# A change to a kernel

A Trainium2 kernel in Tile. Each change is traced through the code before it is run; then its result is given, and at the end why.

## The inputs

From the reference program:

~~~python
D_MODEL = 1024
BATCH = 1
SEQ = 512
DEPTH = 2
CHUNK = 64
Q_BLOCK = 128
N_MIXERS = 2
MEM_LEN = 256
MEM_WIDTH = D_MODEL // 4
MEM_HEADS = 4
MEM_HEAD_DIM = MEM_WIDTH // MEM_HEADS
TOKEN_WIDTH = D_MODEL - MEM_WIDTH
MIX_WIDTH = TOKEN_WIDTH + MEM_WIDTH
DIFF_HEAD_DIM = 64
DIFF_HEADS = TOKEN_WIDTH // (2 * DIFF_HEAD_DIM)
DIFF_PROJ = 3 * TOKEN_WIDTH + MEM_WIDTH
GLA_HEADS = 4
GLA_V_DIM = TOKEN_WIDTH // GLA_HEADS
GLA_K_DIM = GLA_V_DIM // 2
GLA_GATE_RANK = 16
GLA_GATE_TAU = 16.0
GLA_PROJ = 2 * GLA_HEADS * GLA_K_DIM + 2 * TOKEN_WIDTH + GLA_GATE_RANK + MEM_WIDTH
REL_BUCKETS = 32
REL_MAX_DIST = 128
D_FF = ((8 * D_MODEL // 3 + 127) // 128) * 128
CONV_WIDTH = 3
EPS = 1e-6
N_DIFF_LAYERS = (DEPTH + N_MIXERS - 1) // N_MIXERS
N_GLA_LAYERS = DEPTH // N_MIXERS
kernel_name = 'hybrid_diffattn_gla_memxattn_convffn'
_drawn_inputs = setup_inputs
def setup_inputs(seed: int = 0) -> dict:
    key = jax.random.key(seed)
    ks = jax.random.split(key, 21)
    f32 = jnp.float32
    def nrm(k, shape, scale):
        return jax.random.normal(k, shape, f32) * scale
    def gain(k, shape):
        return 1.0 + 0.05 * jax.random.normal(k, shape, f32)
    return {
        'x': nrm(ks[0], (BATCH, SEQ, D_MODEL), 1.0),
        'mem': nrm(ks[1], (BATCH, MEM_LEN, D_MODEL), 1.0),
        'rel_bias': nrm(ks[2], (REL_BUCKETS, DIFF_HEADS), 0.5),
        'attn_norm': gain(ks[3], (DEPTH, D_MODEL)),
        'ffn_norm': gain(ks[4], (DEPTH, D_MODEL)),
        'mem_norm': gain(ks[5], (DEPTH, D_MODEL)),
        'w_in_diff': nrm(ks[6], (N_DIFF_LAYERS, D_MODEL, DIFF_PROJ), D_MODEL ** -0.5),
        'diff_qk_norm': gain(ks[7], (N_DIFF_LAYERS, 2, DIFF_HEAD_DIM)),
        'diff_lambda': nrm(ks[8], (N_DIFF_LAYERS, 4, DIFF_HEAD_DIM), 0.1),
        'diff_out_norm': gain(ks[9], (N_DIFF_LAYERS, 2 * DIFF_HEAD_DIM)),
        'w_in_gla': nrm(ks[10], (N_GLA_LAYERS, D_MODEL, GLA_PROJ), D_MODEL ** -0.5),
        'gla_gate_w': nrm(ks[11], (N_GLA_LAYERS, GLA_GATE_RANK, GLA_HEADS * GLA_K_DIM), GLA_GATE_RANK ** -0.5),
        'gla_gate_b': nrm(ks[12], (N_GLA_LAYERS, GLA_HEADS * GLA_K_DIM), 0.1),
        'gla_out_norm': gain(ks[13], (N_GLA_LAYERS, GLA_V_DIM)),
        'w_mem_kv': nrm(ks[14], (DEPTH, D_MODEL, 2 * MEM_WIDTH), D_MODEL ** -0.5),
        'mem_qk_norm': gain(ks[15], (DEPTH, 2, MEM_HEAD_DIM)),
        'w_out': nrm(ks[16], (DEPTH, MIX_WIDTH, D_MODEL), MIX_WIDTH ** -0.5),
        'w_up': nrm(ks[17], (DEPTH, D_MODEL, 2 * D_FF), D_MODEL ** -0.5),
        'conv_w': nrm(ks[18], (DEPTH, CONV_WIDTH, 2 * D_FF), CONV_WIDTH ** -0.5),
        'conv_b': nrm(ks[19], (DEPTH, 2 * D_FF), 0.02),
        'w_down': nrm(ks[20], (DEPTH, D_FF, D_MODEL), D_FF ** -0.5),
    }
def setup_inputs(seed=0):
    import zlib
    import numpy as np
    out = dict(_drawn_inputs(seed))
    spreads = {}
    factors = {'mem_norm': 8.0,
     'gla_gate_b': 3.493,
     'gla_out_norm': 12.316,
     'mem_qk_norm': 8.0,
     'conv_b': 2.956}
    for name, (base, spread) in spreads.items():
        noise = np.random.default_rng([zlib.crc32(name.encode()), seed]).standard_normal(out[name].shape)
        drawn = base * np.exp(spread * noise) if base else spread * noise
        out[name] = __import__('jax').numpy.asarray(drawn.astype(out[name].dtype))
    for name, factor in factors.items():
        out[name] = (out[name] * factor).astype(out[name].dtype)
    return out
~~~

## The kernel

This version passes the check below. Parts that the changes do not touch are left out, as marked.

~~~python
import math
from bisect import bisect
from collections import deque
from contextlib import ExitStack
from itertools import cycle
import concourse.bass as bass
import concourse.tile as tile
from concourse import mybir
from concourse._compat import with_exitstack
F32 = mybir.dt.float32
F32R = mybir.dt.float32r
I32 = mybir.dt.int32
AF = mybir.ActivationFunctionType
ALU = mybir.AluOpType
AX = mybir.AxisListType
PSUM = bass.MemoryType.PSUM
DRAM = bass.MemoryType.DRAM
D = 1024
S = 512
KT = D // 128
NB = S // 128
MEM = 256
DFF = 2816
NJ = 2 * DFF // 128
EPS = 1e-6
LAM_INIT = 0.8 - 0.6 * math.exp(-0.3 * 0)
WTILE = 1024
HALVES = (6, 5)
XS = 36
WB = 6
TOGETHER = (((0, 2), (0, 0)), ((0, 3),), ((0, 1), (1, 1)), ((1, 2), (1, 0)), ((1, 3),))
NT = 3 * len(TOGETHER)
VNAMES = ('v0', 'v0', 'v2')
SCRIPT = """
    17.75 P0 3.9
    L0 M1 a3 3.4 P1 5.05 a0 0.97
    1.94 a1 T0
    L2 M3 a2 3.57
    T1 4.86 N2 V0 T2 N3 V1 12.33
    L4 P2 4.55 P3 1.62 V2 T3 2.27 T4
    L5 M6 s0 V3 b1 2.6 V4 1.3 T5 1.3
    L7 M8 3.5 T6 F0 3.64 b0
    V5 T7 8.42 V6 s1 N5 N4 F1
    L9 V7 P4 b2 4.45 T8 T9 s2 3.0
    L10 V8 3.55 X P5 q0
    L11 b3 V9 T10 4.2
    L12 F2 V10 s3 T11 3.8 q1 k0
    L13 3.15 l0 V11 T12 3.65
    L14 F3 t0 3.3 V12 T13 t1 l1 3.9 T14 l2 t2 2.3 O k1 t3 s4 l3 v0 t4 V13 V14 t6 t5 1.3 t7 F4 v1 s5 F5 6.15 ! 4.55
"""
ORDER = (('v', 0), ('qk', 1), ('kv', 0), ('qk', 2), ('vm', 2), ('kv', 1))
GLA = ("""
    3.25 g q0 2.0
    z0
    z1
    z2 3.9
    z3 1.95 q1 6.7 E
""", """
    l0 6.85 t0 t3
    l1
    d0 13.05 t2 t1 t5 t7 t4 22.0 p0 9.85 k0
    s0
    d1 S0 t6 a0 v0 v1 a1 S1 p1 o0 o1
    s1 r0 a2 k1
    d2 a3 p2 8.85 S2 0.75 o2 S3 G0 k2 o3 r1
    s2 a4 6.5 a5 S4 2.6 G1 S5
    d3 p3 o4 1.95 f0 0.65 o5 14.95 f1 r2
    s3 f2 a6 G2 1.95 k3 X 3.9 S6 a7 o6 1.0 f3 S7 o7 r3 13.25 G3 f4 f5
""")
K8 = tuple(range(KT))
C4 = tuple(range(4))
PASS = ([[(0, (0, 1, 2)), (1, (0, 1, 2)), (2, (0, 1, 2)), (3, (0, 1, 2))],
         [(0, (3, 4, 6, 7, 5)), (1, (3, 4, 6, 7, 5)), (2, (3, 4, 6, 7, 5)), (3, (3, 4, 6, 7, 5))]],
        [[(0, (0, 1, 2, 6, 7)), (1, (0, 1, 2, 6, 7)), (2, (0, 1, 2, 6, 7)), (3, (0, 1, 2))],
         [(0, (3, 4, 5)), (1, (3, 4, 5)), (2, (3, 4, 5)), (3, (6, 7, 3, 4, 5))]])
def _pieces():
    plan = []
    def piece(key, name, i, ks, *ranges):
        plan.append((key, name, i, ks, ranges))
    for l in range(2):
        if l == 0:
            w = "w_in_diff"
            piece(("qk", 0), w, 0, K8, (0, 256), (768, 1024))
            for key in ORDER:
                if key[0] == "qk":
                    p = key[1]
                    piece(key, w, 0, K8, (256 * p, 256 * p + 256), (768 + 256 * p, 1024 + 256 * p))
                elif key[0] == "kv":
                    piece(key, "w_mem_kv", key[1], K8, (0, 512))
                elif key[0] == "vm":
                    p = key[1]
                    piece(key, w, 0, K8, (1536 + 256 * p, 1792 + 256 * p), (2304, 2560))
                else:
                    p = key[1]
                    piece(key, w, 0, K8, (1536 + 256 * p, 2048 + 256 * p))
        else:
            w = "w_in_gla"
            piece(("gm", 1), w, 0, K8, (2304, 2576))
# ... lines 99 to 113 left out
def _blocks():
    out = []
    for key, name, i, ks, ranges in _pieces():
        w = sum(b - a for a, b in ranges)
        step = WTILE // w
        out.append([(name, i, ks[j:j + step], ranges, w) for j in range(0, len(ks), step)])
    return out
class Filler:
    def __init__(self):
        self.q = deque()
        self.credit = 0.0
    def add(self, cost, fn):
        self.q.append((cost, fn))
    def mark(self, name):
        self.q.append((0.0, name))
    def _pop(self):
        cost, fn = self.q.popleft()
        if isinstance(fn, str):
            return fn
        fn()
        self.credit -= cost
        return None
    def fill(self, us):
        self.credit = min(self.credit, 0.0) + us
        while self.q and (self.credit > 0 or isinstance(self.q[0][1], str)):
            self._pop()
    def need(self, name):
        if any(fn == name for _, fn in self.q):
            credit = self.credit
            while self._pop() != name:
                pass
            self.credit = credit
    def flush(self):
        while self.q:
            self._pop()
        self.credit = 0.0
@with_exitstack
def trunk(ctx, tc, head_d, x_t, mem_t, wpack, cols_a_d, cols_d, conv_d, gate_d, rel_bias, diff_lambda, consts, onehot, out):
    nc = tc.nc
    mm = nc.tensor.matmul
    V, A, G = nc.vector, nc.scalar, nc.gpsimd
    perm = ctx.enter_context(tc.tile_pool(name="perm", bufs=1))
    xs = ctx.enter_context(tc.tile_pool(name="xs", bufs=1))
    wp = ctx.enter_context(tc.tile_pool(name="wp", bufs=2))
    cp = ctx.enter_context(tc.tile_pool(name="cp", bufs=4))
    ps = ctx.enter_context(tc.tile_pool(name="ps", bufs=2, space=PSUM))
    dr = ctx.enter_context(tc.tile_pool(name="dr", bufs=1, space=DRAM))
    ctx.enter_context(tc.manual_schedule(engines={mybir.EngineType.PE}))
    def bank(tag):
        return ps.tile([128, 512], F32, name=f"ps_{tag}", tag=tag)
    def xtile():
        return xs.tile([128, S], F32, name="xt", tag="xs", bufs=XS)
    def split_tiles(pool=None, tag="xs", bufs=XS):
        pool = pool or xs
        return (pool.tile([128, S], F32R, name=tag + "h", tag=tag, bufs=bufs),
                pool.tile([128, S], F32R, name=tag + "l", tag=tag, bufs=bufs))
    def small(name, bufs=None):
        return cp.tile([128, 16], F32, name=name, tag=name, bufs=bufs)
    def blk(b, w=128):
        return slice(w * b, w * b + w)
    C = perm.tile([128, 536], F32, name="C")[:, :512]
    ident = C[:, 0:128]
    MP, MF = C[:, 128:256].bitcast(I32), C[:, 256:384].bitcast(I32)
    eps = perm.tile([128, 1], F32, name="eps")
    V.memset(eps, EPS)
    def transpose(dst, src):
        n = src.shape[0]
        nc.tensor.transpose(dst, src, ident[:n, :n])
    def tables(name):
        tc.keep_in_program_order(A.preload_act_table_set(name))
    def newton(v, y, t):
        V.tensor_mul(t, y, y)
        V.scalar_tensor_tensor(t, t, -0.5, v, op0=ALU.mult, op1=ALU.mult)
        V.scalar_tensor_tensor(y, t, 1.5, y, op0=ALU.add, op1=ALU.mult)
    def rsqrt(src, n, inv, on_dve=False, y=None, later=False):
        v, t = small("rs_v")[:, :n], small("rs_t")[:, :n]
        y = small("rs_y")[:, :n] if y is None else y
        V.tensor_scalar(v, src, inv, EPS, op0=ALU.mult, op1=ALU.add)
        if on_dve:
            V.tensor_scalar(t.bitcast(I32), v.bitcast(I32), 1, None, op0=ALU.logical_shift_right)
            V.tensor_scalar(y.bitcast(I32), t.bitcast(I32), -1.0, 1597463007.0, op0=ALU.mult, op1=ALU.add)
            newton(v, y, t)
            newton(v, y, t)
        else:
            A.activation(y, src, AF.Ln, scale=inv, bias=eps)
            A.activation(y, y, AF.Exp, scale=-0.5)
        if later:
# ... lines 201 to 204 left out
    at = [0]
    def split_weights(c, raw, hi, lo, pin=False):
        ins = A.copy(hi[:, c], raw[:, c])
        if pin:
            tc.keep_in_program_order(ins)
        V.tensor_sub(lo[:, c], raw[:, c], hi[:, c].bitcast(F32))
    def raw_tile():
        return wp.tile([128, WTILE], F32, name="raw", tag="raw", bufs=3)
    def load_raw(raw, n):
        nc.sync.dma_start(raw[:, :n], wpack[at[0], :, :n])
        at[0] += 1
        return raw
# ... lines 217 to 219 left out
    def ahead():
        while len(raw_q) < 3 and done[0] + len(raw_q) < len(order):
            _, n, w = order[done[0] + len(raw_q)]
            raw_q.append(load_raw(raw_tile(), n * w))
    def make_block(raws=None):
        i, n, w = order[done[0]]
        if raws is None:
            ahead()
            raw = raw_q.popleft()
        else:
            raw = raws.pop(0)
        done[0] += 1
        while len(made) <= i:
            made.append([])
        hi, lo = (wp.tile([128, WTILE], F32R, name=t, tag=t, bufs=WB) for t in ("whi", "wlo"))
# ... lines 235 to 239 left out
    def weights(key, by_block=False):
        i = used[0]
        assert plan[i][0] == key, (plan[i][0], key)
        limit = first_of[i] + WB if by_block else first_of[min(i + 2, len(plan))]
        while done[0] < min(max(limit, first_of[i + 1]), len(order)):
            make_block()
        used[0] += 1
        parts, made[i] = made[i], None
        return parts
    def freed(i, k):
        if k in [sum(len(b[2]) for b in blocks[i][:j + 1]) - 1 for j in range(len(blocks[i]))] and done[0] < len(order):
            make_block()
    def split(hi, lo, src, gain):
        A.activation(hi, src, AF.Copy, scale=gain)
        V.scalar_tensor_tensor(lo, src, gain, hi.bitcast(F32), op0=ALU.mult, op1=ALU.subtract)
    F = Filler()
    def gemm(sh, sl, nb, key, w, evac, hook=None, late=False, spare=False):
        got, open_ = [], {}
        piece = [q[0] for q in plan].index(key)
        def unit(b, k0, k1):
            if not got:
                got.extend(weights(key, True))
            if k0 == 0:
                open_[b] = bank("tp" if spare and b == 0 else "lg" if late and b > 1 else "mm")[:, :w]
            p = open_[b]
            for k in range(k0, k1):
                hi, lo = got[k]
                mm(p, sh[k][:, blk(b)], hi, start=k == 0, stop=False)
                mm(p, sh[k][:, blk(b)], lo, start=False, stop=False)
                mm(p, sl[k][:, blk(b)], hi, start=False, stop=k == KT - 1)
                if b == nb - 1:
                    freed(piece, k)
            if k1 == KT:
                if hook is not None and b == 0:
                    hook()
                evac(b, open_.pop(b))
        units = [(b, k) for b in range(nb) for k in range(0, KT, 2)]
        if late:
            units.sort(key=lambda u: u[0] == nb - 1 or u[1] == KT - 2)
        for b, k in units:
            F.add(6 * w / 2370.0, lambda b=b, k=k: unit(b, k, k + 2))
    def product(p, parts, n, pairs, ids=None):
        ids = range(len(parts)) if ids is None else ids
        first, last = (ids[0], ids[-1]) if len(ids) == len(parts) else (0, len(parts) - 1)
        for i in ids:
            (hi, lo), (bh, bl) = parts[i], pairs[i]
            mm(p, hi[:, blk(n)], bh, start=i == first, stop=False)
            mm(p, hi[:, blk(n)], bl, start=False, stop=False)
            mm(p, lo[:, blk(n)], bh, start=False, stop=i == last)
    xT = [None] * KT
    xh, xl = [None] * KT, [None] * KT
    xres = dr.tile([KT, 128, S], F32, name="xres")
    bias_d = dr.tile([6, 640], F32, name="bias_d")
    cols_a = perm.tile([128, 32], F32, name="cols_a")
    cols = perm.tile([128, 26], F32, name="cols")
    cv = [perm.tile([128, 4, NJ], F32, name=f"cv{l}") for l in range(2)]
    nlam = perm.tile([128, 1], F32, name="nlam")
    kmT = [None, perm.tile([128, 2, MEM], F32, name="kmT1")]
    vm = [None, perm.tile([128, 2, MEM], F32, name="vm1")]
    r_x = perm.tile([128, 3, 4], F32, name="r_x")
    r_mem = perm.tile([128, 2], F32, name="r_mem")
    def col(i, t=cols):
        return t[:, i:i + 1]
    c_attn = lambda l, k: col(8 * l + k, cols_a)
    c_mem = lambda l, k: col(16 + 8 * l + k, cols_a)
    c_ffn = lambda l, k: col(8 * l + k)
    c_dq, c_dk = col(16), col(17)
    c_mq = lambda l: col(18 + 2 * l)
    c_mk = lambda l: col(19 + 2 * l)
    c_do = col(22)
    c_go = lambda t: col(23 + t)
    def group_norm(pool, y, nb, ng, d, on_dve=False, pin=False):
        ss = small("ss")
        for b in range(0, nb, 2):
            sq = xtile()[:, :2 * ng * d]
            A.activation(sq, y[:, b:b + 2].rearrange("p b n -> p (b n)"), AF.Square)
            ins = V.reduce_sum(ss[:, b * ng:(b + 2) * ng], sq.rearrange("p (g d) -> p g d", d=d), axis=AX.X)
            if pin and b == 0:
                tc.keep_in_program_order(ins)
        r = rsqrt(ss[:, :nb * ng], nb * ng, 1.0 / d, on_dve)
        yv = y.rearrange("p b (g d) -> p (b g) d", d=d)
        V.tensor_mul(yv, yv, r.unsqueeze(2).to_broadcast([128, nb * ng, d]))
    def bias_parts(rb, rs):
        V.tensor_copy(rs[:64, :6], rb)
        V.tensor_sub(rs[32:64, :6], rb[32:64], rs[32:64, :6].bitcast(F32))
    def bias_rows(rs, oh):
        out = []
        for tag, c in (("lg", slice(0, 512)), ("tp", slice(512, 640))):
            p = bank(tag)[:, :c.stop - c.start]
            mm(p, rs, oh[:, c], start=True, stop=True)
            out.append(p[:6])
        return out
    def lam(lv, lp):
        l2 = small("l2", 1)[:, :2]
        lv4 = lv.rearrange("p (a c b) -> p a c b", a=2, c=2)
        V.tensor_mul(lp, lv4[:, :, 0], lv4[:, :, 1])
        V.reduce_sum(l2, lp, axis=AX.X)
        A.activation(l2, l2, AF.Exp)
        V.scalar_tensor_tensor(nlam, l2[:, 1:2], -LAM_INIT, l2[:, 0:1], op0=ALU.add, op1=ALU.subtract)
    tables("natural_log_exp_and_others")
    memT = [xtile() for _ in range(4)]
    first = [bank("mm"), bank("mm"), bank("sm"), bank("sm")]
    def squares(src, acc):
        sq = xtile()
        A.activation(sq, src, AF.Square)
        if acc[0] is not None:
            V.tensor_add(sq, sq, acc[0])
        acc[0] = sq
    def token_rsqrt(tag, sq, nb, y, on_dve=False):
        p, ss = bank(tag), small("ss")[:, :nb]
        for b in range(nb):
            transpose(p[:, blk(b)], sq[:, blk(b)])
        V.reduce_sum(ss, p[:, :128 * nb].rearrange("p (b n) -> p b n", b=nb), axis=AX.X)
        return rsqrt(ss, nb, 1.0 / D, on_dve, y=y)
    def small_vectors():
        for c in (c_dq, c_mq(0), c_mq(1)):
            V.tensor_scalar_mul(c, c, 0.125)
        V.tensor_scalar_mul(c_do, c_do, 1.0 - LAM_INIT)
        for t in range(3):
            V.tensor_scalar_mul(c_go(t), c_go(t), 0.5)
        lam(lv, xtile()[:, 0:128].rearrange("p (a b) -> p a b", a=2))
    E = mybir.EngineType
    load = nc.sync.dma_start
    with tc.tile_pool(name="ini", bufs=1) as ip, tc.manual_schedule(engines={E.Activation, E.DVE, E.Pool, E.SP}):
        rb = ip.tile([64, 6], F32, name="rb")
        rs = ip.tile([128, 128], F32R, name="rs")
        oh_raw = ip.tile([64, 640], F32, name="oh_raw")
        oh = ip.tile([128, 640], F32R, name="oh")
# ... lines 368 to 370 left out
        G.memset(oh[64:128].bitcast(F32), 0.0)
        p = bank("tp")
        for n in (512, 256, 128):
            mm(p[:, :n], nc.const_aps.tensor_like(0.0, C[:, :128]), nc.const_aps.tensor_like(0.0, p[:, :n]), start=True, stop=True)
        raws = [ip.tile([128, WTILE], F32, name=f"raw{i}") for i in range(4)]
        for t in (blk(0, S // 2), blk(1, S // 2)):
            A.dma_start(raws[0][:, t], wpack[0, :, t])
        head = ip.tile([128, 32 + S], F32, name="head")
# ... lines 379 to 386 left out
        at[0] = 4
# ... lines 388 to 398 left out
        def operands(k):
            if k % 2 == 0:
                split_w[0] = [wp.tile([128, WTILE], F32R, name=n, tag=n, bufs=WB) for n in ("whi", "wlo")]
# ... lines 402 to 404 left out
            if k == 0:
# ... lines 406 to 408 left out
                for t in (blk(0, S // 2), blk(1, S // 2)):
                    split(xh[0][:, t], xl[0][:, t], xT[0][:, t], col(0, head))
            else:
                split(xh[k], xl[k], xT[k], col(k, head))
                split_weights(c, raws[k // 2], hi, lo)
# ... lines 414 to 416 left out
        for k in range(KT):
# ... lines 418 to 425 left out
            if k == KT - 2:
                for b, p in zip(bs, rows):
                    V.tensor_copy(b, p)
                for j in range(4):
                    if j == 3:
                        token_rsqrt("lg", acc[0], NB, r_x[:, 0])
                    make_block(second)
                weights(("qk", 0), True)
                small_vectors()
            hi, lo = parts[k]
            terms = (xh[k], hi), (xh[k], lo), (xl[k], hi)
            full, left, right = slice(0, S), blk(0, S // 2), blk(1, S // 2)
            todo = [(b, i, full) for b in range(NB) for i in range(3)]
            if k == 0:
                todo = [(0, 0, left), (1, 0, left), (0, 0, right), (1, 0, right)] + sorted(
                    [u for u in todo if u[:2] not in ((0, 0), (1, 0))], key=lambda u: u[1])
            for b, i, t in todo:
                xp, w = terms[i]
                mm(first[b][:, t], xp[:, blk(b)], w[:, t], start=k == 0 and i == 0 and t is not right,
                   stop=k == KT - 1 and i == 2)
    for c in range(2):
        load(bias_d[:, 512 * c:min(512 * c + 512, 640)], bs[c])
    load(C[:, 128:384], consts[:, 128:384])
    for i in range(4):
        load(memT[i], mem_t[i])
    for l in range(2):
        load(cv[l].rearrange("p a b -> p (a b)"), conv_d[l])
    mem_acc = [None]
    def mem_squares():
        for i in range(4):
            squares(memT[i], mem_acc)
        sq = mem_acc[0]
        V.tensor_add(sq[:, 0:256], sq[:, 0:256], sq[:, 256:512])
    def mem_kv(l):
        hs, ls = [None] * KT, [None] * KT
        km = [None]
        def operands(ks=range(KT)):
            if l == 0 and km[0] is None:
                mem_squares()
            if km[0] is None:
                km[0] = xtile().rearrange("p (b n) -> p b n", b=2)
            for k in ks:
                if k % 2 == 0:
                    mh, ml = split_tiles()
                c = blk(k % 2, 256)
                hs[k], ls[k] = mh[:, c], ml[:, c]
                split(hs[k], ls[k], memT[k // 2][:, c], c_mem(l, k))
        def ev(b, p):
            A.activation(km[0][:, b], p[:, :256], AF.Copy, scale=r_mem[:, b:b + 1])
            A.activation(vm[l][:, b], p[:, 256:], AF.Copy, scale=r_mem[:, b:b + 1])
        def keys(tag="lg"):
            F.need(f"kv{l}")
            p = bank(tag)
            for hp in range(2):
                for b in range(2):
                    transpose(p[:, 256 * hp + 128 * b:256 * hp + 128 * b + 128], km[0][:, b, blk(hp)])
            A.activation(kmT[l].rearrange("p a b -> p (a b)"), p, AF.Copy, scale=c_mk(l))
        gemm(hs, ls, 2, ("kv", l), 512, ev,
             (lambda: token_rsqrt("lg", mem_acc[0], 2, r_mem)) if l == 0 else None)
        F.add(0.0, lambda: group_norm(None, km[0], 2, 4, 64))
        F.mark(f"kv{l}")
        return operands, keys
    class MemAttn:
        def __init__(self, pool, l, qm, mix, on_dve):
            self.pool, self.l, self.qm, self.mix, self.on_dve = pool, l, qm, mix, on_dve
            self.live = {}
        def norm(self):
            group_norm(self.pool, self.qm, NB, 4, 64, self.on_dve, self.l == 1)
        def queries(self):
            self.qT = [xtile() for _ in range(2)]
            for hp in range(2):
                p = bank("tp")
                for b in range(NB):
                    transpose(p[:, blk(b)], self.qm[:, b, blk(hp)])
                A.activation(self.qT[hp], p, AF.Copy, scale=c_mq(self.l))
        def logits(self, *blocks):
            banks = [(bank(tag), bank(tag)) for _, tag in zip(blocks, ("lg", "sm") if self.l else ("lg", "tp"))]
            for b, pl in zip(blocks, banks):
                for hp in range(2):
                    for j in range(2):
                        hh = blk(j, 64)
                        mm(pl[j][:, blk(hp, 256)], self.qT[hp][hh, blk(b)], kmT[self.l][hh, hp], start=True, stop=True)
            for b, pl in zip(blocks, banks):
                self.softmax(b, pl)
        def softmax(self, b, pl):
            sm, rc = small("smm")[:, :4], small("rcm")[:, :4]
            for j in range(2):
                nm = small("nmm")
                V.tensor_reduce(nm[:, :2], pl[j].rearrange("p (a b) -> p a b", a=2), axis=AX.X, op=ALU.max,
                                        negate=True)
                pe = xtile()
                for hp in range(2):
                    A.activation(pe[:, blk(hp, 256)], pl[j][:, blk(hp, 256)], AF.Exp, bias=nm[:, hp:hp + 1],
                                 accum_out=sm[:, 2 * j + hp:2 * j + hp + 1])
                V.reciprocal(rc[:, blk(j, 2)], sm[:, blk(j, 2)])
                pv = pe.rearrange("p (a b) -> p a b", a=2)
                V.tensor_mul(pv, pv, rc[:, blk(j, 2)].unsqueeze(2).to_broadcast([128, 2, 256]))
                self.live[2 * b + j] = pe
        def turn(self, u, tag="tp"):
            pe = self.live[u]
            pt = bank(tag)
            for t in range(4):
                transpose(pt[:, blk(t)], pe[:, blk(t)])
            pT = xtile()
            (V.tensor_copy if self.l or u % 2 == 0 else A.copy)(pT, pt)
            self.live[u] = pT
        def values(self, pair, tag="sm"):
            if pair == 0:
                self.out = [split_tiles() if self.l else split_tiles(self.pool, "mx", 4) for _ in range(2)]
            po = bank(tag)
            for b in range(2):
                pT = [self.live.pop(2 * (2 * pair + b) + j) for j in range(2)]
                for hp in range(2):
                    for kb in range(2):
                        for j in range(2):
                            mm(po[blk(j, 64), blk(2 * hp + b)], vm[self.l][:, kb, blk(2 * hp + j, 64)],
                               pT[j][:, blk(2 * hp + kb)], start=kb == 0, stop=kb == 1)
            for hp in range(2):
                mh, ml = self.out[hp]
                split(mh[:, blk(pair, 256)], ml[:, blk(pair, 256)], po[:, blk(hp, 256)], 1.0)
            if pair == 1:
                self.mix[6:] = self.out
    def do(script, doing):
        for what in script.split():
            if what[0].isdigit():
                F.fill(float(what))
            else:
                doing[what[0]](int(what[1:] or 0))
    def diff_layer(pool, mix, acc):
        r = r_x[:, 0]
        qm = pool.tile([128, NB, MEM], F32, name="qm", bufs=1)
        kmT[0] = pool.tile([128, 2, MEM], F32, name="kmT0", bufs=1)
        vm[0] = pool.tile([128, 2, MEM], F32, name="vm0", bufs=1)
        vm1 = pool.tile([128, NB, 256], F32, name="v0", bufs=1)
        vv = pool.tile([128, NB, 512], F32, name="vv", bufs=1)
        vs = [vv[:, :, 0:256], vv[:, :, 256:512], vm1]
        qk = {}
        def halves(d0, d1):
            def ev(b, p):
                A.activation(d0[:, b], p[:, :256], AF.Copy, scale=r[:, b:b + 1])
                A.activation(d1[:, b], p[:, 256:], AF.Copy, scale=r[:, b:b + 1])
            return ev
        def project_qk(pr):
            qk[pr] = (pool.tile([128, NB, 256], F32, name="qs", bufs=1),
                      pool.tile([128, NB, 256], F32, name="ks", bufs=1))
            gemm(xh, xl, NB, ("qk", pr), 512, halves(*qk[pr]))
            F.mark(f"qk{pr}")
        heads, pairs, scales = {}, {}, {}
        def norms(pr, i):
            F.need(f"qk{pr}")
            group_norm(pool, qk[pr][i], NB, 4, 64)
        def prepare(h):
            pr, j = divmod(h, 2)
            t2 = []
            for src, g, nm in zip(qk[pr], (c_dq, c_dk), ("qT", "kT")):
                dst = pool.tile([128, S], F32, name=nm, bufs=3)
                p = bank("tp")
                for b in range(NB):
                    transpose(p[:, blk(b)], src[:, b, blk(j)])
                A.activation(dst, p, AF.Copy, scale=g)
                t2.append(dst)
            if j == 0:
                pairs[pr] = dict(s2=small("smd").rearrange("p (m b) -> p m b", b=8), nm=small("nmd"), rc=small("rcd"))
            heads[h] = dict(q=t2[0], k=t2[1], v=vs[pr], j=j, left=NB)
        live = {}
        def members(t):
            pr, s = divmod(t, len(TOGETHER))
            out, at = [], 0
            for j, i in TOGETHER[s]:
                out.append((2 * pr + j, i, 4 * j + i, at))
                at += 128 * (i + 1)
            return pr, out, at
        def bias(h):
            bt = heads[h]["bt"] = pool.tile([128, S], F32, name="bt", bufs=2)
            src = bass.AP(tensor=bias_d.tensor, offset=bias_d[h].offset + 1, ap=[[1, 128], [1, 512]])
            nc.sync.dma_start(bt, src)
            G.memset(bt[0:64, 0:64], -1e30)
        def logits(t, tag="lg"):
            pr, group, _ = members(t)
            P = pairs[pr]
            s2, nm, rc = P["s2"], P["nm"], P["rc"]
            for h, _, _, _ in group:
                if "bt" not in heads[h]:
                    bias(h)
            pls = bank(tag), bank(tag)
            for h, i, _, at in group:
                nk = 128 * (i + 1)
                cuts = (0, nk) if i == 0 else (0, nk // 2, nk)
                for k0, k1 in zip(cuts, cuts[1:]):
                    for m in range(2):
                        hh = blk(m, 64)
                        mm(pls[m][:, at + k0:at + k1], heads[h]["q"][hh, blk(i)], heads[h]["k"][hh, k0:k1],
                           start=True, stop=True)
            e = xtile(), xtile()
            for m in range(2):
                for h, i, g, at in group:
                    c = slice(at, at + 128 * (i + 1))
                    n1 = nm[:, 8 * m + g:8 * m + g + 1]
                    V.tensor_tensor_reduce(
                        out=e[m][:, c], in0=pls[m][:, c], in1=heads[h]["bt"][:, 127 + 128 * i::-1], scale=-1.0,
                        scalar=1e38, op0=ALU.add, op1=ALU.min, accum_out=n1)
                    A.activation(e[m][:, c], e[m][:, c], AF.Exp, scale=-1.0, bias=n1,
                                              accum_out=s2[:, m, g:g + 1])
            ids = sorted(g for _, _, g, _ in group)
            step = max(ids[-1] - ids[0], 1)
            b, lr = slice(ids[0], ids[-1] + 1, step), slice(8 + ids[0], 9 + ids[-1], step)
            V.reciprocal(rc[:, b], s2[:, 1, b])
            V.scalar_tensor_tensor(rc[:, lr], rc[:, b], nlam, s2[:, 0, b], op0=ALU.mult, op1=ALU.mult)
            for _, i, g, at in group:
                c = slice(at, at + 128 * (i + 1))
                V.scalar_tensor_tensor(e[1][:, c], e[1][:, c], rc[:, 8 + g:9 + g], e[0][:, c],
                                                    op0=ALU.mult, op1=ALU.add)
            live[t] = e[1]
        def turn(t):
            _, _, n = members(t)
            pt = bank("tp")
            for c in range(0, n, 128):
                transpose(pt[:, c:c + 128], live[t][:, c:c + 128])
            wT = xtile()
            A.copy(wT[:, :n], pt[:, :n])
            live[t] = wT
        def values(t):
            pr, group, _ = members(t)
            wT = live.pop(t)
            for h, i, _, at in group:
                H = heads[h]
                if "po" not in H:
                    F.need(VNAMES[pr])
                    H["po"] = bank("sm")
                for kb in range(i + 1):
                    mm(H["po"][:, blk(i)], wT[:, at + 128 * kb:at + 128 * kb + 128], H["v"][:, kb, blk(H["j"])],
                       start=kb == 0, stop=kb == i)
                H["left"] -= 1
                if H["left"] == 0:
                    output(h, pairs[pr]["s2"][:, 0, 4 * H["j"]:4 * H["j"] + NB])
        def output(h, s0):
            po = heads[h]["po"]
            rs, ss, sq = small("rs0")[:, :NB], small("ss")[:, :NB], xtile()
            V.reciprocal(rs, s0)
            for b in range(NB):
                A.activation(sq[:, blk(b)], po[:, blk(b)], AF.Square, scale=rs[:, b:b + 1],
                                     accum_out=ss[:, b:b + 1])
            y, close = rsqrt(ss, NB, 1.0 / 128, later=True)
            def scale():
                close()
                V.tensor_mul(rs, rs, y)
                o = heads[h]["o"] = pool.tile([128, NB, 128], F32, name="o", bufs=2)
                V.tensor_mul(o, po.rearrange("p (b d) -> p b d", d=128),
                                     rs.unsqueeze(2).to_broadcast([128, NB, 128]))
            scales[h] = scale
        def finish(h):
            p = bank("tp")
            for b in range(NB):
                transpose(p[:, blk(b)], heads[h]["o"][:, b])
            mh, ml = split_tiles()
            split(mh, ml, p, c_do)
            mix[h] = (mh, ml)
        qk[0] = (pool.tile([128, NB, 256], F32, name="qs", bufs=1),
                 pool.tile([128, NB, 256], F32, name="ks", bufs=1))
        ev = halves(*qk[0])
        for b in range(NB):
            ev(b, first[b])
        norms(0, 0)
        norms(0, 1)
        ma = MemAttn(pool, 0, qm, mix, False)
        ops, keys = [None] * 2, [None] * 2
        for key in ORDER:
            if key[0] == "qk":
                project_qk(key[1])
            elif key[0] == "kv":
                ops[key[1]], keys[key[1]] = mem_kv(key[1])
            elif key[0] == "vm":
                gemm(xh, xl, NB, key, 512, halves(vs[key[1]], qm))
                F.mark(f"v{key[1]}")
            else:
                gemm(xh, xl, NB, key, 512, lambda b, p: A.activation(
                    vv[:, b], p, AF.Copy, scale=r[:, b:b + 1]), spare=key == ORDER[0])
                F.mark(f"v{key[1]}")
        out_proj(0, mix, 0, None)
        last = []
        doing = {
            "L": logits, "M": lambda i: logits(i, "tp"), "T": turn, "V": values, "P": prepare, "F": finish,
            "N": lambda i: norms(i // 2, i % 2), "a": lambda i: ops[0]((2 * i, 2 * i + 1)),
            "b": lambda i: ops[1]((2 * i, 2 * i + 1)), "k": lambda i: keys[i]("sm"),
            "q": lambda i: ma.queries() if i else (F.need("v2"), ma.norm()),
            "l": lambda i: ma.logits(i), "t": ma.turn, "v": lambda i: ma.values(i, "sm"),
            "s": lambda i: scales.pop(i)(), "X": lambda i: load_x(x_t),
            "O": lambda i: last.append(out_proj(0, mix, 1, acc, 5)), "!": lambda i: F.flush()}
        do(SCRIPT, doing)
        last[0]()
        F.flush()
    def gla_layer(pool, mix, acc):
        r = r_x[:, 2]
        qm = pool.tile([128, NB, MEM], F32, name="qm", bufs=1)
        q = pool.tile([128, NB, 384], F32, name="q", bufs=1)
        k = pool.tile([128, NB, 384], F32, name="k", bufs=1)
        v = pool.tile([128, NB, 768], F32, name="gv", bufs=1)
        rr = pool.tile([128, NB, 768], F32, name="rr", bufs=1)
        gl = xtile().rearrange("p (b n) -> p b n", b=NB)
        G.memset(gl, 0.0)
        gl3, gw3 = split_tiles()
        gl3, gw3 = gl3[:96], gw3[:96, :384]
        rq, rh = small("rq", 2), small("rh", 1)
        def scales():
            token_rsqrt("sm", acc[0], NB, r_x[:, 2], True)
            V.tensor_scalar_mul(rq[:, :NB], r, 96.0 ** -0.5)
            V.tensor_scalar_mul(rh[:, :NB], r, 0.5)
        def copy(dst, src, b, sc=r):
            A.activation(dst, src, AF.Copy, scale=sc[:, b:b + 1])
        def ev_gl(b, p):
            copy(gl[:, b, :16], p[:, :16], b)
            copy(qm[:, b], p[:, 16:], b)
        def ev_r(b, p, off, w):
            th = xtile()[:, :w]
            d = rr[:, b, off:off + w]
            A.activation(th, p, AF.Tanh, scale=rh[:, b:b + 1])
            copy(d, p, b)
            V.scalar_tensor_tensor(d, th, 1.0, d, op0=ALU.add, op1=ALU.mult)
        def ev0(b, p):
            copy(q[:, b], p[:, :384], b, rq)
            copy(k[:, b, :128], p[:, 384:], b)
        def ev1(b, p):
            copy(k[:, b, 128:], p[:, :256], b)
            copy(v[:, b, :256], p[:, 256:], b)
        gemm(xh, xl, NB, ("gm", 1), 272, ev_gl, scales, True)
        F.flush()
        gemm(xh, xl, NB, ("g", 0), 512, ev0)
        gemm(xh, xl, NB, ("g", 1), 512, ev1)
        F.mark("qk")
        gemm(xh, xl, NB, ("g", 2), 512, lambda b, p: copy(v[:, b, 256:], p, b))
        F.mark("v")
        gemm(xh, xl, NB, ("g", 3), 512, lambda b, p: ev_r(b, p, 0, 512))
        F.mark("r0")
        gemm(xh, xl, NB, ("g", 4), 256, lambda b, p: ev_r(b, p, 512, 256))
        F.mark("r1")
        ma = MemAttn(pool, 1, qm, mix, True)
        G.memset(gl3.bitcast(F32), 1.0)
        G.memset(gl3[32:64].bitcast(F32), 0.0)
# ... lines 764 to 766 left out
        def turn_gate(i):
            p = bank("tp")
            for b in range(NB):
                transpose(p[:, blk(b)], gl[:, b])
            A.copy(gl3[0:16], p[:16])
            A.copy(gl3[64:80], p[:16])
            V.tensor_sub(gl3[32:48], p[:16], gl3[0:16].bitcast(F32))
# ... lines 774 to 777 left out
        def decay_sums(h):
            pz = bank(("lg", "sm")[h % 2])
            mm(pz[:96], gw3[:, blk(h, 96)], gl3, start=True, stop=True)
            t, la = xtile()[:96], xtile()[:96]
            A.activation(t, pz[:96], AF.Abs)
            A.activation(t, t, AF.Exp, scale=-1.0)
            A.activation(t, t, AF.Ln, bias=1.0)
            V.scalar_tensor_tensor(la, pz[:96], 0.0, t, op0=ALU.min, op1=ALU.subtract)
            sums[h] = pool.tile([96, S], F32, name=f"gs{h}", bufs=1)
            V.tensor_tensor_scan(sums[h], keep, la, 0.0, op0=ALU.mult, op1=ALU.add)
        do(GLA[0], {
            "g": turn_gate, "q": lambda i: ma.queries() if i else ma.norm(), "z": decay_sums,
            "E": lambda i: tables("exp_and_others"), "t": ma.turn, "l": lambda i: ma.logits(2 * i, 2 * i + 1),
            "v": lambda i: ma.values(i)})
        egs = [xtile()[:96] for _ in range(2)]
        ie, ed, qi, ke, ki = (xtile()[:96] for _ in range(5))
# ... lines 794 to 811 left out
        def products(h):
            eg = egs[h % 2].rearrange("p (b c n) -> p b c n", b=NB, c=2)
            hs = blk(h, 96)
            pq, pk = bank("tp"), bank("tp")
            for b in range(NB):
                transpose(pq[:96, blk(b)], q[:, b, hs])
            for b in range(NB):
                transpose(pk[:96, blk(b)], k[:, b, hs])
            x = qx[h] = pool.tile([96, NB, 192], F32, name="qx", bufs=2)
            x = x.rearrange("p b (c n) -> p b c n", n=64)
# ... lines 822 to 827 left out
        def scores(h):
            pp = bank("lg")
            for b in range(NB):
                mm(pp[:, blk(b)], ke[:, blk(b)], qi[:, blk(b)], start=True, stop=True)
            V.copy_predicated(sv, MF.unsqueeze(1).to_broadcast([128, NB, 128]),
                              pp.rearrange("p (b n) -> p b n", b=NB))
        def past_scores(h, b2):
            pp = bank("lg")
            for b in (2 * b2, 2 * b2 + 1):
                mm(pp[:, blk(b % 2, 192)], ki[:, blk(b)], qx[h][:, b], start=True, stop=True)
            pv = pp[:, :384].rearrange("p (b c n) -> p b c n", b=2, c=3)
            V.copy_predicated(
                sv[:, 2 * b2:2 * b2 + 2].rearrange("p b (c n) -> p b c n", c=2),
                MP.rearrange("p (c n) -> p c n", c=2).unsqueeze(1).to_broadcast([128, 2, 2, 64]), pv[:, :, 0:3:2])
            A.copy(sv[0:64, 2 * b2:2 * b2 + 2, 64:128], pv[0:64, :, 1])
        def turn_keys(h):
            pt = bank("tp")
            for b in range(3):
                transpose(pt[:, blk(b, 96)], ed[:, blk(b)])
            kd[h] = pool.tile([128, 3, 96], F32, name="kd", bufs=1)
            A.copy(kd[h].rearrange("p b d -> p (b d)"), pt[:, :288])
        state = {}
        def states(h, b2):
            if h:
                F.need("v")
            p = bank("lg")
            bs = (0, 1) if b2 == 0 else (2,)
            for b in bs:
                mm(p[:96, blk(b % 2, 192)], kd[h][:, b], v[:, b, blk(h, 192)], start=True, stop=True)
            for b in bs:
                sl = p[:96, blk(b % 2, 192)]
                sn = pool.tile([96, 192], F32, name="st", bufs=4)
                if b == 0:
                    V.tensor_copy(sn, sl)
                else:
                    V.scalar_tensor_tensor(sn, state[b - 1], e2[h][:, b:b + 1], sl, op0=ALU.mult, op1=ALU.add)
                state[b] = sn
        def outputs(h, b2):
            hv = blk(h, 192)
            if b2 == 0:
                o_[h] = pool.tile([128, NB, 192], F32, name="go", bufs=2)
            po = bank("sm")
            for b in (2 * b2, 2 * b2 + 1):
                oc = blk(b % 2, 192)
                mm(po[:, oc], s[:, blk(b)], v[:, b, hv], start=True, stop=b == 0)
                if b:
                    mm(po[:, oc], qx[h][:, b, 0:128], state[b - 1], start=False, stop=True)
            A.copy(o_[h][:, 2 * b2:2 * b2 + 2].rearrange("p b d -> p (b d)"), po[:, :384])
        rn = {}
        def norm(h):
            ss = small("ss")[:, :NB]
            for b in range(0, NB, 2):
                sq = xtile()[:, :384]
                A.activation(sq, o_[h][:, b:b + 2].rearrange("p b n -> p (b n)"), AF.Square)
                V.reduce_sum(ss[:, b:b + 2], sq.rearrange("p (g d) -> p g d", d=192), axis=AX.X)
            rn[h] = rsqrt(ss, NB, 1.0 / 192, True, y=small("rs0")[:, :NB])
        def gate(h):
            F.need(f"r{h // 2}")
            for b in range(NB):
                hv = rr[:, b, blk(h, 192)]
                V.scalar_tensor_tensor(hv, o_[h][:, b], rn[h][:, b:b + 1], hv, op0=ALU.mult, op1=ALU.mult)
        def finish(t):
            p = bank("tp")
            for b in range(NB):
                transpose(p[:, blk(b)], rr[:, b, blk(t)])
            mh, ml = split_tiles()
            split(mh, ml, p, c_go(t % 3))
            mix[t] = (mh, ml)
        do(GLA[1], {
            "d": decays, "p": products, "s": scores, "a": lambda i: past_scores(i // 2, i % 2), "k": turn_keys,
            "S": lambda i: states(i // 2, i % 2), "o": lambda i: outputs(i // 2, i % 2), "r": norm, "G": gate,
            "f": finish, "X": lambda i: (load_x(xres), out_proj(1, mix, 0, None)),
            "t": lambda u: ma.turn(u, {5: "lg", 7: "lg", 4: "sm"}.get(u, "tp")), "l": lambda i: ma.logits(2 * i, 2 * i + 1),
            "v": lambda i: ma.values(i)})
        F.flush()
    def load_x(src):
        for k in range(KT):
            xT[k] = xtile()
            nc.sync.dma_start(xT[k], src[k])
    def update(n, p, gain, acc):
        V.tensor_add(xT[n], xT[n], p)
        if gain is None:
            return
        xh[n], xl[n] = split_tiles()
        split(xh[n], xl[n], xT[n], gain(n))
        squares(xT[n], acc)
    def out_proj(l, mix, part, acc, late=None):
        got, kk = {}, dict(PASS[l][part])
        turns = cycle(("mm", "mm", "sm", "sm") if late is not None else ("mm", "sm") if acc else ("mm",))
        def unit(n, i):
            c, ks = n // 2, kk[n // 2]
            if i == 0:
                if c not in got:
                    got[c] = weights(("o", l, part, c))
                got["p", n] = bank(next(turns))
            p = got["p", n]
            product(p, got[c], n % 2, [mix[k] for k in ks], (i,))
            if i == len(ks) - 1:
                update(n, p, None if acc is None else (lambda k: c_ffn(l, k)), acc)
        def give(units):
            for u in units:
                F.add(0.65, lambda u=u: unit(*u))
        units = [(2 * c + n, i) for c, ks in PASS[l][part] for n in range(2) for i in range(len(ks))]
        if late is None:
            return give(units)
        early = [u for u in units if u[0] < 4 and kk[u[0] // 2][u[1]] != late]
        if l == 0:
            early.sort(key=lambda u: u[1] >= 2)
        give([u for u in early if u[0] < 3])
        return lambda: give([u for u in early if u[0] == 3] + [u for u in units if u not in early])
    gate_raw = [None]
    def ffn(pool, l, acc):
        rB = pool.tile([128, S], F32, name="rB", bufs=1)
        us = [pool.tile([128, S + 128], F32, name=f"u{i}", bufs=1)[:, :S + 2] for i in range(4)]
# ... lines 942 to 944 left out
        def up(parts, n):
            i = nu[0]
            nu[0] += 1
            p = bank("mm" if i % 4 < 2 else "sm")
            product(p, parts, n, list(zip(xh, xl)))
            return p, us[i % 4]
        def conv(p, u, j):
            V.tensor_mul(u[:, 2:], p, rB)
            c = pool.tile([128, S], F32, name="cvo", bufs=6)
            A.activation(c, u[:, 2:], AF.Identity, scale=cv[l][:, 2, j:j + 1], bias=cv[l][:, 3, j:j + 1])
            V.scalar_tensor_tensor(c, u[:, 1:S + 1], cv[l][:, 1, j:j + 1], c, op0=ALU.mult, op1=ALU.add)
            V.scalar_tensor_tensor(c, u[:, 0:S], cv[l][:, 0, j:j + 1], c, op0=ALU.mult, op1=ALU.add)
            return c
        def row_scales(sq):
            p = bank("tp")
            (one, _), (hi, lo) = split_tiles(), split_tiles()
            G.memset(one[:, :128].bitcast(F32), 1.0)
# ... lines 962 to 971 left out
        for half, nq in enumerate(HALVES):
            mids = []
            for q in range(base, base + nq):
                wa = weights(("ua", l, q))
                wg = None
                for n in range(2):
# ... lines 978 to 985 left out
                    V.tensor_mul(ca, ca, cg)
                    mh, ml = split_tiles() if len(mids) < 5 else split_tiles(pool, "mid", 18)
                    A.copy(mh, ca)
                    V.tensor_sub(ml, ca, mh.bitcast(F32))
# ... lines 990 to 994 left out
            for c in range(4):
                if last and l == 0 and c == 0:
                    gw = gate_raw[0] = pool.tile([128, S], F32, name="cvo", bufs=6)[:96, :384]
                    G.memset(gw, 0.0)
                    for b in range(3):
                        load(gw[32 * b:32 * b + 17], gate_d)
                pn = bank("lg"), bank("tp")
                parts = weights(("dn", l, base, c))
                final = last and l == 1 and c == 3
                for n in range(2):
                    cut = len(parts) - 2 if final and n else len(parts)
                    product(pn[n], parts[:cut], n, mids)
                for n in range(2):
                    if final and n == 1:
                        V.tensor_add(xT[7], xT[7], pn[n])
                        for t, tag, queue in ((blk(0, S // 2), "mm", nc.sync), (blk(1, S // 2), "sm", nc.scalar)):
                            p = bank(tag)[:, :S // 2]
                            product(p, parts[cut:], n, [(bh[:, t], bl[:, t]) for bh, bl in mids[cut:]])
                            V.tensor_add(xT[7][:, t], xT[7][:, t], p)
                            queue.dma_start(out[7, :, t], xT[7][:, t])
                        continue
                    update(2 * c + n, pn[n], (lambda k: c_attn(1, k)) if last and l == 0 else None, acc2)
                    if last and l == 0:
                        nc.sync.dma_start(xres[2 * c + n], xT[2 * c + n])
# ... lines 1019 to 1023 left out
    for l in range(2):
        with tc.tile_pool(name=f"at{l}", bufs=2) as pool:
            mix = [None] * 8
            sums, acc = acc, [None]
            if l == 0:
                diff_layer(pool, mix, acc)
            else:
                gla_layer(pool, mix, sums)
                out_proj(1, mix, len(PASS[1]) - 1, acc)
                F.flush()
        with tc.tile_pool(name=f"ff{l}", bufs=2) as pool:
# ... lines 1035 to 1038 left out
    same = (i[:, None] // 64) == (i[None, :] // 64)
# ... lines 1040 to 1050 left out
def kernel(**inputs):
# ... lines 1052 to 1059 left out
    def wide(a, n):
        return a.reshape(n, 128).T
# ... lines 1062 to 1087 left out
    for name, a in layouts.items():
        a = np.ascontiguousarray(a)
        arrays[f"in_{name}_dram"] = a
        args.append(nc.dram_tensor(f"in_{name}_dram", a.shape, mybir.dt.from_np(a.dtype),
                                   kind="ExternalInput").ap())
    args.append(nc.dram_tensor("out_0_dram", (KT, 128, S), F32, kind="ExternalOutput").ap())
# ... lines 1094 to 1098 left out
~~~

## The check

Each version is built for the chip and then run in the instruction-level simulator with its race detector on. The run must end, and the outputs must be finite and agree with the reference within bounds. A version can fail by a data race, a semaphore race, a deadlock, NaN or inf, wrong values, a read of memory that it has not written, or a refusal by the build. The simulator fills memory that was never written with NaN and refuses most reads of bytes that still belong to an earlier tile. Tile gives a tile its slot at its first write; tiles of one tag take their slots in the order in which the code first writes them, while other ready work may be reordered; a deadlock over slots is found when the kernel is built.

## Change 1, to the kernel above

~~~diff
--- before.py
+++ after.py
@@ -32,16 +32,15 @@
 NT = 3 * len(TOGETHER)
 VNAMES = ('v0', 'v0', 'v2')
 SCRIPT = """
-    17.75 P0 3.9
-    L0 M1 a3 3.4 P1 5.05 a0 0.97
+    17.75 P0 P1 3.9
+    L0 M1 a3 8.45 a0 0.97
     1.94 a1 T0
-    L2 M3 a2 3.57
-    T1 4.86 N2 V0 T2 N3 V1 12.33
-    L4 P2 4.55 P3 1.62 V2 T3 2.27 T4
-    L5 M6 s0 V3 b1 2.6 V4 1.3 T5 1.3
-    L7 M8 3.5 T6 F0 3.64 b0
-    V5 T7 8.42 V6 s1 N5 N4 F1
-    L9 V7 P4 b2 4.45 T8 T9 s2 3.0
+    L2 M3 a2 8.43 N2 V0 T1 N3 4.0 T2 V1 w 8.33
+    L4 P2 6.17 V2 T3 2.27 T4
+    L5 M6 s0 V3 b1 2.6 V4 T5 P3 2.6
+    L7 M8 7.14 T6 F0 b0
+    V5 T7 8.42 T8 V6 s1 N5 N4 F1
+    L9 V7 P4 b2 4.45 s2 3.0 T9
     L10 V8 3.55 X P5 q0
     L11 b3 V9 T10 4.2
     L12 F2 V10 s3 T11 3.8 q1 k0
@@ -480,8 +479,7 @@
                 for b in range(2):
                     transpose(p[:, 256 * hp + 128 * b:256 * hp + 128 * b + 128], km[0][:, b, blk(hp)])
             A.activation(kmT[l].rearrange("p a b -> p (a b)"), p, AF.Copy, scale=c_mk(l))
-        gemm(hs, ls, 2, ("kv", l), 512, ev,
-             (lambda: token_rsqrt("lg", mem_acc[0], 2, r_mem)) if l == 0 else None)
+        gemm(hs, ls, 2, ("kv", l), 512, ev)
         F.add(0.0, lambda: group_norm(None, km[0], 2, 4, 64))
         F.mark(f"kv{l}")
         return operands, keys
@@ -577,9 +575,9 @@
         def prepare(h):
             pr, j = divmod(h, 2)
             t2 = []
-            for src, g, nm in zip(qk[pr], (c_dq, c_dk), ("qT", "kT")):
+            for src, g, nm, tag in zip(qk[pr], (c_dq, c_dk), ("qT", "kT"), {1: ("sm", "sm"), 3: ("tp", "lg")}.get(h, ("tp", "tp"))):
                 dst = pool.tile([128, S], F32, name=nm, bufs=3)
-                p = bank("tp")
+                p = bank(tag)
                 for b in range(NB):
                     transpose(p[:, blk(b)], src[:, b, blk(j)])
                 A.activation(dst, p, AF.Copy, scale=g)
@@ -708,7 +706,7 @@
             "N": lambda i: norms(i // 2, i % 2), "a": lambda i: ops[0]((2 * i, 2 * i + 1)),
             "b": lambda i: ops[1]((2 * i, 2 * i + 1)), "k": lambda i: keys[i]("sm"),
             "q": lambda i: ma.queries() if i else (F.need("v2"), ma.norm()),
-            "l": lambda i: ma.logits(i), "t": ma.turn, "v": lambda i: ma.values(i, "sm"),
+            "w": lambda i: token_rsqrt("lg", mem_acc[0], 2, r_mem), "l": lambda i: ma.logits(i), "t": ma.turn, "v": lambda i: ma.values(i, "sm"),
             "s": lambda i: scales.pop(i)(), "X": lambda i: load_x(x_t),
             "O": lambda i: last.append(out_proj(0, mix, 1, acc, 5)), "!": lambda i: F.flush()}
         do(SCRIPT, doing)
~~~

### Trace

1. The hunks.
 - SCRIPT: `P1` moves before the 3.9 fill, `T1`/`T2`/`T8`/`T9` move, and `P3` moves from before `V2` to after `T5`. The fills are regrouped and a new token `w` appears. PSUM tags tp, lg, sm and mm, the pool tags qs, ks, qT and kT, and the filler's progress are touched.
 - `mem_kv`: the hook that ran `token_rsqrt("lg", mem_acc[0], 2, r_mem)` is removed from the kv0 gemm. This concerns `r_mem` [128,2].
 - `prepare`: head 1 uses banks ("sm","sm"), head 3 ("tp","lg"), the others ("tp","tp").
 - `doing`: `"w"` issues that same `token_rsqrt`.

2. Filler arithmetic. `fill` sets `min(credit, 0.0) + us` and pops while credit is above 0, so N units are popped with N = ceil(total us / cost). A unit of width 512 costs 3072/2370 = 1.29620. `need` restores the credit and pops only if its mark is still queued. The queue is v0 (units 1–16), qk1 (17–32), kv0 (33–40, two blocks of four), qk2 (41–56), and then vm2, kv1 and out_proj.
 Running totals:
 - 17.75: 14 units. `P0 P1`.
 - 21.65: 17 units, with mark v0 passed.
 - 30.10: 24 units. 31.07: 24. 33.01: 26.
 - 41.44: 31 units cost 40.182, so the 32nd is popped. qk1 is complete and its mark is popped. `N2`, `V0` and `N3` therefore drain nothing extra.
 - 45.44: 35 units cost 45.367, leaving 0.073 of credit, so the 36th is popped.
 - `T2 V1 w`, then 53.77: 42 units. The zero-cost group norm and the kv0 mark pass at 40.

3. Is `r_mem` written before its first reader? Unit 36 is kv0 block 0, k 6..8. There `k1 == KT`, so `evac(b, open_.pop(b))` runs `ev(0, p)`, with `scale=r_mem[:, b:b + 1]`. It is issued inside the 4.0 fill. `w` stands after that fill, two tokens later. The removed hook ran directly before `evac` for b == 0, and no other printed line writes `r_mem`. Thus in program order the first evacuation of kv0 scales by bytes that nothing has written. The later `w` can only become a write after that read. Block 1 (unit 40) follows `w` and is fine. This is a fault, by a margin of 0.073 us of credit.

4. The inputs of `w`: `mem_acc[0]` is set by `mem_squares()`, called in the first `operands`, which is `a3`, long before `w`. `token_rsqrt` takes a bank "lg" and transposes two blocks of `sq[:, 0:256]`, which the final `V.tensor_add` wrote. The operands are SBUF into PSUM through PE, then a DVE reduction: legal. All four `a` tokens come before unit 33, so `hs`/`ls` are filled when the kv0 matmuls run.

5. `prepare(1)` earlier: does it read ready data? `qk[0]` was evacuated and normalised by `norms(0, 0)` and `norms(0, 1)` before the script. `qT` and `kT` have bufs=3. Heads 0, 1 and 2 take three slots, and head 3 needs head 0's. Head 0 is read by L0, M1 and L2 (TOGETHER steps 0 to 2), all before `P3`. No problem with those slots. The "sm" banks for head 1 are drained by `A.activation(dst, p, ...)` and the earlier "sm" users `first[2:]` by `ev`, neither waiting on later PE work.

6. `P3` later: what does it hold? `prepare(3)` has pr = 1 and transposes `src[:, b, blk(j)]` from both tiles of `qk[1]`. Those tiles are `name="qs"` and `name="ks"` with `bufs=1`. `project_qk(2)` makes another pair of the same names, whose first write is the evacuation of qk2 block 0. That write needs the slots which `qk[1]` keeps until head 3's transposes have read it.
 Progress up to `P3`:
 - `L4 P2 6.17`: total 59.94, 47 units, so 7 of qk2. Block 0's evacuation (unit 44) is already issued.
 - `V2 T3 2.27`: total 62.21. 47 units cost 60.922, so the 48th is popped. Blocks 0 and 1 are complete.
 - `T4 L5 M6 s0 V3 b1 2.6`: credit is −0.0077 + 2.6 = 2.592. Unit 49 leaves 1.296 and unit 50 leaves about −0.0001. Units 49 and 50 are qk2 block 2, k 0..4.
 - `V4 T5 P3`.
 So block 2's matmuls precede head 3's transposes in the code.

7. Can PE pass block 2? Its `open_[b] = bank("mm")` (neither spare nor late) is the third qk2 tile of tag mm, with bufs=2. It needs block 0's bank, freed only when `halves` has copied it by two ACT activations into the new qs and ks. Those activations wait for `qk[1]` to be released, which waits for the transposes of `P3`. PE is under `tc.manual_schedule(engines={mybir.EngineType.PE})`, so those transposes stay behind block 2's matmuls. The chain is:
 block 2 matmul → mm slot → block 0 copy → qs slot → `P3` transpose → behind block 2 matmul.
 It closes on itself. Reordering ACT does not help, since the copy itself lacks a slot.

8. Did the older script avoid this? Its `P3` came at 53.77 + 4.55 = 58.32, which is 45 units, five of qk2: inside block 1, before any third mm bank. The count agrees with a version that builds. The same limit for head 1 and qk1 is respected in the new script, since `P1` precedes unit 17.

9. Remaining places. `T8` follows `M8`, so `live[8]` exists, and `V8` comes later. `T9` follows `L9` and precedes `V9`. `T1` precedes `V1`, and `T2` follows `L2`. Head 3's `lg` bank is emptied by its own copy to `kT`. Its `kT` slot is head 0's, free after L2. `L7` and `M8` use `heads[3]` after `P3`: steps 2 and 3 of pair 1 include j = 1, at t = 7 and t = 8. `M6` is step 1, head 2 alone, so nothing before `P3` needs head 3. These close.

10. Weighing. There are two independent faults. `r_mem` is read in program order before `w` writes it, which would show as a read of unwritten bytes once run. The slot cycle among mm, qs/ks and the PE order is certain on every schedule, and a slot deadlock is found while the kernel is built, ahead of any simulation. Whether the builder objects to the `r_mem` read even earlier is not shown. The forecast is a deadlock at build, with the unwritten read as the next candidate.

Verdict before the run: it deadlocks (chance of passing: 3 in 100).

### Result

The version deadlocked.

~~~text
DeadlockException: Deadlock detected!
Tile whi_1313 (needed by I-1315, InstTensorCopy from kernel.py::206) is waiting for a slot of tag 'whi' (without tag= or offset=, a tile's tag is its name) of pool 'wp' (bufs=6); all of that tag's slots are held by whi_1006, whi_1018, whi_1030, whi_1042, whi_882, whi_894.
Tile raw_1317 (needed by I-1318, InstDMACopy from kernel.py::213) is waiting for a slot of tag 'raw' (without tag= or offset=, a tile's tag is its name) of pool 'wp' (bufs=3); all of that tag's slots are held by raw_1022, raw_1034, raw_1046.
Tile bt_1676 (needed by I-1677, InstDMACopy from kernel.py::599) is waiting for a slot of tag 'bt' (without tag= or offset=, a tile's tag is its name) of pool 'at0' (bufs=2); all of that tag's slots are held by bt_1183, bt_1319.
Tile qs_458 (needed by I-1121, InstActivation from kernel.py::563) is waiting for a slot of tag 'qs' (without tag= or offset=, a tile's tag is its name) of pool 'at0' (bufs=1); all of that tag's slots are held by qs_456.
Tile ps_mm_1240 (needed by I-1241, InstMatmult from kernel.py::266) is waiting for a slot of tag 'mm' of pool 'ps' (bufs=2); all of that tag's slots are held by ps_mm_1064, ps_mm_1123.
If the tiles on a line above must be live at the same time, raise bufs= for their tag or give some of them another tag.
  line 1092, in kernel: with _tile.TileContext(nc) as tc:
~~~

## Trying a fix

Steps 6 and 7: `ps_mm_1240` waits on `ps_mm_1064` and `ps_mm_1123`; `qs_458`, needed by I-1121, waits on `qs_456`. `P3` must precede qk2 unit 49; after 6.17 keeps the fills. Step 3 requires `w` before unit 36, so ahead of 4.0.

~~~diff
--- before.py
+++ after.py
@@ -36,7 +36,7 @@
     L0 M1 a3 8.45 a0 0.97
     1.94 a1 T0
-    L2 M3 a2 8.43 N2 V0 T1 N3 4.0 T2 V1 w 8.33
-    L4 P2 6.17 V2 T3 2.27 T4
-    L5 M6 s0 V3 b1 2.6 V4 T5 P3 2.6
+    L2 M3 a2 8.43 N2 V0 T1 N3 w 4.0 T2 V1 8.33
+    L4 P2 6.17 P3 V2 T3 2.27 T4
+    L5 M6 s0 V3 b1 2.6 V4 T5 2.6
     L7 M8 7.14 T6 F0 b0
     V5 T7 8.42 T8 V6 s1 N5 N4 F1
~~~

At `P3` 47 units are out, inside qk2 block 1, so no third mm bank precedes the transposes that release `qs_456`. At `w` 32 units are out, so `r_mem` is written before unit 36 reads it. The lg bank of `w` waits only for the readers of L2's banks, and head 3's lg bank for L4's. Fill totals stay. The remaining risk is xs pressure or a rotation of tp around the moved turns; both counts appear to close. Chance of passing: 88 in 100.

The patched version passed the check.

The run confirms that both moves together clear the deadlock and the check; it tests neither alone, and it was not on a chip. The patch cures the fault. It gives up the later places of `P3` and `w` and keeps the fill totals and the new bank tags. By the same count `P3` could also stand just before `L5`, where 48 units are out; that place was not run. The numbers in the try hold on a recount.

## Why change 1 failed

The deciding rule comes from the code: `tc.manual_schedule(engines={mybir.EngineType.PE})` keeps PE in program order, so the last transposes that read a `bufs=1` tile must not stand behind a matmul whose bank waits for that tile's slot. Before the change `P3` came inside block 1 of qk2, where no third `mm` bank was yet asked for.

The second rule is that a write must stand before its reader in the program. The removed hook wrote `r_mem` directly before the first kv0 evacuation, wherever the filler issued it; a script token does so only if its unit count is right.

On a chip. The build stops while the instructions are being ordered, so no program exists and nothing reaches a chip.

The trace in hindsight. The forecast was right, and steps 6 and 7 decided it. The message names the slots and the waiting copy; the `P3` link comes from the code. Recounted, the unit totals of steps 2, 6 and 8 hold. Step 3 has one miscount, "two tokens later": after `4.0` come `T2`, `V1`, then `w`, the third.

Its finding stands on the printed lines: unit 36 reads `r_mem` inside the 4.0 fill, before `w` writes it. That fault was never seen in a run, since the build stopped first. The patched version lacks it, with `w` at 32 units. No deciding step rested on left-out lines.

To carry over. When a script change moves the last reader of a `bufs=1` tile later on an engine kept in program order, count the filler units issued before it, and check that none on that engine needs a bank whose release waits for that tile's slot. When a hook becomes a script token, count the units again: its write must precede the first evacuation that reads it.
